# A change to a kernel

A Trainium2 kernel in raw Bass. Each change is traced through the code before it is run; then its result is given, and at the end why.

## The inputs

From the reference program:

~~~python
D_MODEL = 1024
BATCH = 1
SEQ = 256
DEPTH = 2
DEC_BATCH = 8
DEC_SEQ = 1
PAST_LEN = 2048
PAGE_SIZE = 128
N_LAYERS_A = (DEPTH + 1) // 2
N_LAYERS_B = DEPTH // 2
DN_HEADS = 8
DN_DK = 128
DN_DV = 128
DN_QK_W = DN_HEADS * DN_DK
DN_V_W = DN_HEADS * DN_DV
CONV_WIDTH = 4
CONV_CH = 2 * DN_QK_W + DN_V_W
CHUNK = 64
POOL_WINDOWS = (2, 4, 8, 16)
POOL_GROUPS = len(POOL_WINDOWS)
POOL_W = D_MODEL
POOL_GW = POOL_W // POOL_GROUPS
POOL_BUF = max(POOL_WINDOWS) - 1
N_MEM = 256
X_HEADS = 4
X_DH = 128
X_W = X_HEADS * X_DH
D_FF = 2816
N_EXPERTS = 8
TOP_K = 2
D_FF_EXPERT = 3584
A_IN_W = CONV_CH + DN_V_W + 2 * DN_HEADS + X_W
A_MIX_W = DN_V_W + X_W
B_IN_W = POOL_W + X_W
B_MIX_W = POOL_W + X_W
EPS = 1e-6
kernel_name = "hybrid_deltanet_pool_memxattn_decode_step"
_drawn_inputs = setup_inputs
def setup_inputs(seed: int = 0) -> dict:
    key = jax.random.key(seed)
    ks = iter(jax.random.split(key, 40))
    def nrm(shape, scale):
        return jax.random.normal(next(ks), shape, jnp.float32) * scale
    def gain(shape):
        return 1.0 + nrm(shape, 0.1)
    na, nb = N_LAYERS_A, N_LAYERS_B
    return {
        'x_prompt': nrm((BATCH, SEQ, D_MODEL), 1.0),
        'x_sample': nrm((DEC_BATCH, DEC_SEQ, D_MODEL), 1.0),
        'state_dn': nrm((na, DEC_BATCH, DN_HEADS, DN_DK, DN_DV), 0.1),
        'state_dn_conv': nrm((na, DEC_BATCH, CONV_WIDTH - 1, CONV_CH), 1.0),
        'state_pool': nrm((nb, DEC_BATCH, POOL_BUF, POOL_W), 1.0),
        'cache_mem_k': nrm((DEPTH, DEC_BATCH, N_MEM, X_HEADS, X_DH), 1.0),
        'cache_mem_v': nrm((DEPTH, DEC_BATCH, N_MEM, X_HEADS, X_DH), 1.0),
        'mem_prompt': nrm((BATCH, N_MEM, D_MODEL), 1.0),
        'a_norm1': gain((na, D_MODEL)),
        'a_w_in': nrm((na, D_MODEL, A_IN_W), D_MODEL ** -0.5),
        'a_conv_w': nrm((na, CONV_WIDTH, CONV_CH), CONV_WIDTH ** -0.5),
        'a_a_log': jnp.log(jax.random.uniform(next(ks), (na, DN_HEADS), jnp.float32, 1.0, 16.0)),
        'a_dt_bias': -4.0 + nrm((na, DN_HEADS), 0.5),
        'a_o_norm': gain((na, DN_DV)),
        'a_w_out': nrm((na, A_MIX_W, D_MODEL), A_MIX_W ** -0.5),
        'a_norm2': gain((na, D_MODEL)),
        'a_ffn_wi': nrm((na, D_MODEL, 2 * D_FF), D_MODEL ** -0.5),
        'a_ffn_wo': nrm((na, D_FF, D_MODEL), D_FF ** -0.5),
        'b_norm1': gain((nb, D_MODEL)),
        'b_w_in': nrm((nb, D_MODEL, B_IN_W), D_MODEL ** -0.5),
        'b_pool_w': nrm((nb, POOL_GROUPS, POOL_GW, POOL_GW), POOL_GW ** -0.5),
        'b_pool_scale': gain((nb, POOL_W)),
        'b_w_out': nrm((nb, B_MIX_W, D_MODEL), B_MIX_W ** -0.5),
        'b_norm2': gain((nb, D_MODEL)),
        'b_router': nrm((nb, D_MODEL, N_EXPERTS), D_MODEL ** -0.5),
        'b_moe_wi': nrm((nb, N_EXPERTS, D_MODEL, 2 * D_FF_EXPERT), D_MODEL ** -0.5),
        'b_moe_wo': nrm((nb, N_EXPERTS, D_FF_EXPERT, D_MODEL), D_FF_EXPERT ** -0.5),
        'm_norm': gain((DEPTH, D_MODEL)),
        'm_w_k': nrm((DEPTH, D_MODEL, X_W), D_MODEL ** -0.5),
        'm_w_v': nrm((DEPTH, D_MODEL, X_W), D_MODEL ** -0.5),
        'final_norm': gain((D_MODEL,)),
    }
def setup_inputs(seed=0):
    import zlib
    import numpy as np
    out = dict(_drawn_inputs(seed))
    spreads = {}
    factors = {}
    for name, (base, spread) in spreads.items():
        noise = np.random.default_rng([zlib.crc32(name.encode()), seed]).standard_normal(out[name].shape)
        drawn = base * np.exp(spread * noise) if base else spread * noise
        out[name] = __import__('jax').numpy.asarray(drawn.astype(out[name].dtype))
    for name, factor in factors.items():
        out[name] = (out[name] * factor).astype(out[name].dtype)
    return out
~~~

## The kernel

This version passes the check below. Parts that the changes do not touch are left out, as marked.

~~~python
from contextlib import ExitStack
import numpy as np
import concourse.bass as bass
from concourse import mybir
F32 = mybir.dt.float32
F32R = mybir.dt.float32r
I32 = mybir.dt.int32
ALU = mybir.AluOpType
ACT = mybir.ActivationFunctionType
AX = mybir.AxisListType.X
P = 128
D = 1024
KD = D // P
# ... lines 14 to 23 left out
NM = 256
MT = NM // P
# ... lines 26 to 28 left out
FT = FF // P
# ... lines 30 to 38 left out
DCH = 2048
DRAW = 2
DSET = 2
ARENA = DRAW * DCH + DSET * 2 * DCH
WREG = 28672
FQ = FE // 8
UCH = 4 * FQ
XCH = 2 * D
NUP, NDOWN = 4 * KD, KE // 2
PERX = NUP + NDOWN
RUP, RDOWN = WREG // UCH, WREG // XCH
RSTART = WREG // 2
assert RUP * UCH == WREG and RDOWN * XCH == WREG and NUP % RUP == 0 and NDOWN == RDOWN
# ... lines 52 to 58 stand in the diff
         ("wo", 16, FT // 2 * P, True), ("b_in", 6, 2048, True), ("vc1", 1, 2048, False), ("b_out", 8, 12 * P, True)]
POOL_ORDER = [6, 7, 4, 5, 2, 3, 0, 1]
A_BANK = [4, 5, 6, 7] + [6, 7] * 16
B_BANK = A_BANK[:12]
AQ, AZ = 4, 28
NU = KD + 2
SUM_BANK = {2: 7, 3: 2}
# ... lines 66 to 68 left out
OUT_NEED = [2, 3, 4, 5, 6, 6, 6, 6, 7, 8, 9, 10]
# ... lines 70 to 74 left out
HALVED = [n for n, (kind, _) in enumerate(DENSE) if SPLIT[kind]]
TURN = {n: q for q, n in enumerate(HALVED)}
RUN = {n: ("mkv", "a_in").count(k) or 2 * ("a_out", "wi", "wo", "b_in").count(k) or 3 for n, (k, _) in enumerate(DENSE)}
# ... lines 78 to 89 left out
def build(nc, ins, outs):
    ctx = ExitStack()
    with ctx:
# ... lines 93 to 108 left out
        sb("weights", WREG + 32)
# ... lines 110 to 112 left out
        draw = [ring[:, i * DCH:(i + 1) * DCH] for i in range(DRAW)]
        dhi = [at(f"dhi{i}", DRAW * DCH + 2 * i * DCH, DCH, F32R) for i in range(DSET)]
        dlo = [at(f"dlo{i}", DRAW * DCH + (2 * i + 1) * DCH, DCH, F32R) for i in range(DSET)]
        PP = [ctx.enter_context(nc.psum_tensor(f"PP{i}", [P, 1024], F32)) for i in range(4)]
        def bank(b):
            return PP[b // 2][:, (b % 2) * 512:(b % 2) * 512 + 512]
# ... lines 119 to 132 left out
        state = ring[:, DRAW * DCH:DRAW * DCH + DBH * P]
        assert DBH * P == DSET * 2 * DCH
        memh = [at(f"memh{i}", arena + 4096 * i, 2048, F32R) for i in range(2)]
        meml = [at(f"meml{i}", arena + 4096 * i + 2048, 2048, F32R) for i in range(2)]
# ... lines 137 to 166 left out
        memT = cut(gen, 1056, KD * NM).rearrange("p (k t) -> p k t", k=KD)
# ... lines 168 to 171 left out
        rsm, rtok, itok = cut(gen, SC + 7640, NM), cut(gen, SC + 7896, MT), cut(gen, SC + 7900, MT)
# ... lines 173 to 274 left out
        chunk_loaded = [sem(f"chunk_loaded{i}") for i in range(RUP)]
        slot_loaded = [sem(f"slot_loaded{i}") for i in range(DRAW)]
        names = {}
        def s(name):
            if name not in names:
                names[name] = sem(name)
            return names[name]
        block = ctx.enter_context(nc.Block())
        def read_by(n):
            kind, i = DENSE[n]
            return {"mkv": ("mkv_mm", 2 * (i + 1)), "a_in": ("ain_mm", 2 * (i + 1)),
# ... lines 286 to 292 stand in the diff
            return dhi[q % DSET][:, 0:w], dlo[q % DSET][:, 0:w]
        def dense_high(a, n):
            x, q = arrived(a, n), TURN[n]
            if q >= DSET:
                name, count = read_by(HALVED[q - DSET])
                a.wait_ge(s(name), count)
            a.activation(halves(n)[0], x, ACT.Copy).then_inc(s("d_hi"), 1)
        def dense_low(v, n):
            v.wait_ge(s("d_hi"), TURN[n] + 1)
            high, low = halves(n)
            v.tensor_tensor(low, draw[n % DRAW][:, 0:WIDTH[DENSE[n][0]]], high.bitcast(F32), ALU.subtract)\
                .then_inc(s("d_lo"), 1)
# ... lines 305 to 316 left out
        def new_state(v, r):
            for g in range(4):
                v.wait_ge(s("sd_outer"), 4 * r + g + 1)
                for q in range(4):
                    n = 16 * r + 4 * q + g
                    sl = state[:, n * P:(n + 1) * P]
                    ins_ = v.scalar_tensor_tensor(out=sl, in0=sl, scalar=sgb[:, n:n + 1], in1=bank(4 + g)[:, q * P:(q + 1) * P],
                                                  op0=ALU.mult, op1=ALU.add)
                ins_.then_inc(s("state_new"), 1)
# ... lines 326 to 340 stand in the diff
                if (kind, i) == ("a_in", 2):
                    cached("kc0", 0, 0)
                    cached("kc0", 1, 1)
                if (kind, i) == ("a_in", 3):
                    sp.wait_ge(s("mkv_mm"), 16)
                    cached("kc0", 2, 2)
# ... lines 347 to 360 left out
                if (kind, i) == ("a_out", 0):
                    sp.wait_ge(s("ain_mm"), 36)
                    for x in range(4):
                        sl = slice(x * DCH, (x + 1) * DCH)
                        sp.dma_start(state[:, sl], ins["state"][x]).then_inc(s("state_loaded"), 16)
# ... lines 366 to 369 left out
                if (kind, i) == ("b_in", 4):
                    sp.wait_ge(s("wo_mm"), 2 * KD)
                    for x in range(4):
                        sp.dma_start(cache_of(x), ins["kc1"][x]).then_inc(chunk_loaded[x], 16)
                if (kind, i) == ("b_out", 0):
                    for x in range(4):
                        sp.wait_ge(s("cache_mm"), 9 + x)
                        sp.dma_start(cache_of(x), ins["vc1"][x] if x else ins["pool"][0]).then_inc(chunk_loaded[x], 16)
                if n >= DRAW:
                    old = n - DRAW
                    name, count = ("d_lo", TURN[old] + 1) if SPLIT[DENSE[old][0]] else read_by(old)
                    sp.wait_ge(s(name), count)
                sp.dma_start(draw[n % DRAW][:, 0:WIDTH[kind]], ins[kind][i]).then_inc(slot_loaded[n % DRAW], 16)
            def load_up(e, c):
                sp.dma_start(up_of(c), ins["w_up"][bass.ds(e * NUP + c, 1)].rearrange("a p n -> p (a n)"))\
                    .then_inc(chunk_loaded[UP_SEM[c % RUP]], 16)
            def load_down(e, j):
                sp.dma_start(down_of(j), ins["w_down"][bass.ds(e * NDOWN + j, 1)].rearrange("a p n -> p (a n)"))\
                    .then_inc(chunk_loaded[j], 16)
# ... lines 389 to 402 left out
            for c in range(RUP):
                if c == 1:
                    sp.wait_ge(s("att_o"), 4)
                    sp.dma_start(grow2, ins["grow2"]).then_inc(s("consts_loaded"), 16)
# ... lines 407 to 412 left out
            sp.dma_start(gfin, ins["gfin"]).then_inc(s("consts_loaded"), 16)
# ... lines 414 to 437 left out
        def _(pool):
# ... lines 439 to 462 left out
            for i in range(4):
                pool.wait_ge(s("state_new"), 4 * (i + 1))
                pool.dma_start(outs["state"][i], state[:, i * DCH:(i + 1) * DCH]).then_inc(s(f"state_stored{i // 2}"), 16)
# ... lines 466 to 469 left out
            pool.dma_start(poolbuf, ins["poolbuf"]).then_inc(s("poolbuf_loaded"), 16)
# ... lines 471 to 506 left out
        def _(a):
# ... lines 508 to 514 left out
            def high(dst, src, n, tiles, ready):
                for k in tiles:
                    ready(k)
                    a.activation(dst[:, k * n:(k + 1) * n], src[:, k, :], ACT.Copy).then_inc(s("m_hi"), 1)
            def next_high(n):
                q = TURN[n] + DSET
                if q < len(HALVED) and RUN[HALVED[q]] == RUN[n]:
# ... lines 522 to 549 stand in the diff
            root(rt[:, 0:T], bank(3)[:, 0:T]).then_inc(s("norm_rt"), 1)
            next_high(4)
            high(uh[0], u, T, range(2), lambda k: a.wait_ge(s("norm_u"), k + 3))
            next_high(5)
            high(uh[0], u, T, range(2, KD), lambda k: a.wait_ge(s("norm_u"), k + 3))
            next_high(6)
            next_high(7)
            a.wait_ge(s("logits_mm"), 1)
            a.wait_ge(s("zeroed"), 1)
            a.activation(gba[:, 0:2, :], bank(1)[:, 0:32].rearrange("p (t c) -> p t c", t=2), ACT.Copy).then_inc(s("gba_out"), 1)
            a.activation(gba[0:NS, 2, :], bank(1)[0:NS, 32:48], ACT.Copy).then_inc(s("gba_out"), 1)
# ... lines 561 to 568 left out
            def history(m0, m1):
                cb = convio[:, 0:576].rearrange("p (m b j) -> p m b j", m=CT, b=NS)
                for b in range(NS):
                    a.activation(smp[:, m0:m1, b, 0:CW - 1], cb[:, m0:m1, b, :], ACT.Copy).then_inc(s("conv_rows"), 1)
# ... lines 573 to 576 left out
            def sample_query(l):
                a.activation(q_diag[l].rearrange("p (x f) -> p x f", x=XH)[:, :, 0:NS * NS:NS + 1], cq[:, :, SEQ:T], ACT.Copy)\
                    .then_inc(s("sat_in"), 1)
            def prompt_exp(l, t):
                a.wait_ge(s("att_max"), 3 * l + t + 1)
                for x in range(XH):
                    a.activation(Pr[l][:, t * 1024 + x * NM:t * 1024 + (x + 1) * NM], PP[t][:, x * NM:(x + 1) * NM], ACT.Exp,
                                 bias=anm[:, t * 4 + x:t * 4 + x + 1], scale=P ** -0.5,
                                 accum_out=asum[:, t * 4 + x:t * 4 + x + 1]).then_inc(s("att_exp"), 1)
            def prompt_turned(l, t, src):
                a.wait_ge(s("att_tr"), 3 * l + t + 1)
                a.activation(PrT[l].rearrange("p (n t c) -> p n t c", t=2, c=P)[:, :, t, :],
                             src[:, :].rearrange("p (n c) -> p n c", c=P), ACT.Copy).then_inc(s("att_pt"), 1)
            def sample_exp(l, src):
                a.wait_ge(s("att_max"), 3 * l + 3)
                a.activation(P32[l], src[:, 0:NM], ACT.Exp, bias=anm[:, 0:1], scale=P ** -0.5,
                             accum_out=asum[:, 0:1]).then_inc(s("att_exp"), 1)
            def sample_weights(l, src):
                a.wait_ge(s("att_tr"), 3 * l + 3)
                a.activation(p_diag[l].rearrange("p (m f) -> p m f", m=MT * XH)[:, :, 0:NS * NS:NS + 1],
                             src[:, 0:MT * P].rearrange("p (m r) -> p m r", r=32)[:, :, 0:NS], ACT.Copy).then_inc(s("sat_in"), 1)
            def sample_out(l, src):
                a.wait_ge(s("cache_mm"), 8 * l + 8)
                a.activation(O32[l], src[:, 0:P], ACT.Copy).then_inc(s("sat_in"), 1)
            def a_evict(t):
                a.wait_ge(s("ain_mm"), t + 1)
                src = bank(A_BANK[t])
                if t < AQ:
                    a.activation(cq[:, t, :], src[:, 0:T], ACT.Copy).then_inc(s("ain_out"), 1)
                elif t < AZ:
# ... lines 607 to 609 left out
                    a.activation(pre[:, t - AQ, CW - 1:CW - 1 + SEQ], src[:, 0:SEQ], ACT.Copy)
                    a.activation(smp[:, t - AQ, :, CW - 1], src[:, SEQ:T], ACT.Copy).then_inc(s("ain_out"), 1)
# ... lines 612 to 623 left out
            for t in range(36):
# ... lines 625 to 627 left out
                if t % 2:
                    next_high(AT["a_in", t // 2])
# ... lines 630 to 639 left out
                if t == 14:
                    a.wait_ge(s("att_o"), 1)
                    a.activation(cat[:, H:H + XH, 0:SEQ], PP[0][:, :].rearrange("p (m c) -> p m c", m=XH), ACT.Copy)\
# ... lines 643 to 648 left out
                if t == 19:
                    a.wait_ge(s("att_o"), 2)
                    a.activation(cat[:, H:H + XH, SEQ:T], bank(5)[:, 0:P].rearrange("p (x r) -> p x r", r=32)[:, :, 0:NS],
                                 ACT.Copy).then_inc(s("att_cat"), 1)
# ... lines 653 to 668 left out
            a.activation(kqrow, bank(4)[:, 0:P], ACT.Copy).then_inc(s("sd_row"), 1)
            a.wait_ge(s("sd_rows"), 1)
            a.activation(krow, bank(6)[:, 0:P], ACT.Copy).then_inc(s("sd_row"), 1)
            def half(b, g):
                return b[:, g * 512:(g + 1) * 512]
            for lv in range(1, NLVL):
                for st in range(4):
                    a.wait_ge(s("dl_tt"), 4 * (lv - 1) + st + 1)
                    a.activation(half(Tb[st // 2], st % 2), bank(st), ACT.Copy).then_inc(s("dl_t"), 1)
                for st in range(4):
                    a.wait_ge(s("dl_xx"), 4 * (lv - 1) + st + 1)
                    a.activation(half(Xb[st // 2], st % 2), bank(st), ACT.Copy).then_inc(s("dl_x"), 1)
                if lv == 1:
                    a.wait_ge(s("sd_rows"), 2)
                    a.activation(urow, bank(6)[:, 0:P], ACT.Copy).then_inc(s("sd_row"), 1)
            def inverted(c):
                for g in range(2):
                    a.wait_ge(s("dl_uu"), 2 * c + g + 1)
                    a.activation(half(Tb[c], g), bank(2 * c + g), ACT.Copy).then_inc(s("dl_u"), 1)
            cat_h = cath[0].rearrange("p (k t) -> p k t", t=T)
            parts = (slice(0, P), slice(P, T))
# ... lines 690 to 699 left out
            a.activation(cat_h[:, H:H + XH, :], cat[:, H:H + XH, :], ACT.Copy).then_inc(s("m_hi"), 1)
            a.wait_ge(s("dl_o"), 1)
            a.activation(cat[:, 0:H, parts[0]], PP[3][:, :].rearrange("p (m c) -> p m c", m=H), ACT.Copy).then_inc(s("dl_cat"), 1)
# ... lines 703 to 707 left out
            a.activation(cat_h[:, 0:H, parts[0]], cat[:, 0:H, parts[0]], ACT.Copy).then_inc(s("m_hi"), 1)
            a.wait_ge(s("state_stored0"), 32)
            dense_high(a, AT["a_out", 0])
            a.wait_ge(s("dl_o"), 2)
            a.activation(cat[:, 0:H, SEQ - P:SEQ], PP[2][:, :].rearrange("p (m c) -> p m c", m=H), ACT.Copy).then_inc(s("dl_cat"), 1)
# ... lines 713 to 716 left out
            for i in range(2):
                a.wait_ge(s("on_done"), 2 + i)
                a.activation(cat_h[:, 4 * i:4 * i + 4, parts[1]], cat[:, 4 * i:4 * i + 4, parts[1]], ACT.Copy).then_inc(s("m_hi"), 1)
            a.wait_ge(s("state_stored1"), 32)
            dense_high(a, AT["a_out", 1])
            def residual_norm(i, last, b):
                for t in range(KD):
                    tiles_ = last(t)
                    for n in tiles_[:-1] if t == KD - 1 else tiles_:
                        next_high(n)
                    a.wait_ge(s("h_new"), (i - 2) * KD + t + 1)
                    a.activation(uh[i - 1][:, t * T:(t + 1) * T], h[:, t, :], ACT.Copy, scale=gains[:, b + t:b + t + 1])\
                        .then_inc(s("m_hi"), 1)
                    a.activation(sq[:, t * T:(t + 1) * T], h[:, t, :], ACT.Square).then_inc(s("norm_sq"), 1)
                next_high(tiles_[-1])
# ... lines 732 to 735 left out
            for f in range(FT):
# ... lines 737 to 740 left out
                next_high(AT["wi", f])
                a.wait_ge(s("wi_prod"), f + 1)
                a.activation(hidh[:, f * T:(f + 1) * T], hidf[f % 2], ACT.Copy).then_inc(s("hid_hi"), 1)
            residual_norm(3, lambda t: [AT["wo", 2 * t], AT["wo", 2 * t + 1]], GB1)
            cat_hb = cath[1].rearrange("p (k t) -> p k t", t=T)
            def pool_high(n):
                for q in range(2 * n, 2 * n + 2):
                    m = POOL_ORDER[q]
                    a.wait_ge(s("pm_mm"), q + 1)
                    a.activation(cat_hb[:, m, :], bank(POOL_BANK[q])[:, 0:T], ACT.Copy, scale=gains[:, GPS + m:GPS + m + 1])\
                        .then_inc(s("m_hi"), 1)
            next_high(AT["b_in", 0])
            next_high(AT["b_in", 1])
# ... lines 754 to 757 left out
            next_high(AT["b_in", 2])
            prompt_exp(1, 1)
            prompt_turned(1, 0, PP[0])
            next_high(AT["b_in", 3])
# ... lines 762 to 764 left out
            a.activation(cat_hb[:, H:H + XH, 0:SEQ], PP[0][:, :].rearrange("p (m c) -> p m c", m=XH), ACT.Copy).then_inc(s("m_hi"), 1)
            sample_weights(1, bank(5))
            dense_high(a, AT["b_out", 0])
            pool_high(0)
            pool_high(1)
            dense_high(a, AT["b_out", 1])
            sample_out(1, bank(4))
            a.wait_ge(s("att_o"), 4)
            a.activation(cat_hb[:, H:H + XH, SEQ:T], bank(5)[:, 0:P].rearrange("p (x r) -> p x r", r=32)[:, :, 0:NS], ACT.Copy)\
                .then_inc(s("m_hi"), 1)
# ... lines 775 to 780 left out
            for t in range(KD - DSET):
                next_high(AT["b_out", t])
                if t == 4:
                    a.wait_ge(s("xt_mm"), 4)
                    a.wait_ge(s("zeroed"), 5)
                    token_square(2, 0, slice(0, 512))
                    a.activation(home[2][0:NS, 0:512], bank(5)[0:NS, :], ACT.Copy).then_inc(s("xt_out"), 1)
            for t in range(2):
                token_square(t, 0, slice(0, 512))
            a.activation(troot[:, 0:1], epsc[:, 0:1], ACT.Sqrt)
            a.wait_ge(s("xt_mm"), KD)
            for t in range(2):
                token_square(t, 1, slice(512, D))
            token_square(2, 1, slice(0, 512)).then_inc(s("norm_sq"), 1)
            a.activation(home[2][0:NS, 512:D], bank(5)[0:NS, :], ACT.Copy).then_inc(s("xt_out"), 1)
# ... lines 796 to 798 left out
            for t in range(3):
                n = P if t < 2 else NS
                a.wait_ge(s("xt_tok"), t + 1)
                a.activation(turned_view(xth, t, n), by_quarters(t, n), ACT.Copy).then_inc(s("xt_hi"), 1)
            for t in range(2):
                a.activation(home[t], PP[t][:, :], ACT.Copy).then_inc(s("xt_out"), 1)
            a.wait_ge(s("gat_mm"), 1)
            a.activation(xs.rearrange("p (s k c) -> p s k c", s=SG, k=KD), gathered(PP[3]), ACT.Copy).then_inc(s("xt_out"), 1)
# ... lines 807 to 810 left out
            def expert(st, last):
# ... lines 812 to 817 left out
                if last:
                    a.wait_ge(s("pos_mm"), 2)
                    a.activation(spread[0:C, :], bank(0)[0:C, 0:384], ACT.Copy).then_inc(s("xt_hi"), 1)
                    a.activation(yroot[:, 0:1], epsc[:, 0:1], ACT.Sqrt)
                    for g in range(2):
                        a.wait_ge(s("y_part"), st * 2 + (g + 3))
                        a.activation(yth[0:C, g * 512:(g + 1) * 512], yslot[0:C, g * 512:(g + 1) * 512], ACT.Copy)\
# ... lines 825 to 835 left out
        def _(v):
# ... lines 837 to 841 left out
            m_lo = [0]
            def low(dst, high_, src, n, k):
                m_lo[0] += 1
                v.wait_ge(s("m_hi"), m_lo[0])
                v.tensor_tensor(dst[:, k * n:(k + 1) * n], src[:, k, :], high_[:, k * n:(k + 1) * n].bitcast(F32), ALU.subtract)\
                    .then_inc(s("m_lo"), 1)
            def next_low(n):
                q = TURN[n] + DSET
                if q < len(HALVED) and RUN[HALVED[q]] == RUN[n]:
                    dense_low(v, HALVED[q])
# ... lines 852 to 855 left out
                        ins_ = v.tensor_tensor(buf[:, k * n:(k + 1) * n], buf[:, k * n:(k + 1) * n], buf[:, (k - 1) * n:k * n], ALU.add)
                        if k < KD - 1:
                            link(ins_)
                        else:
                            ins_.then_inc(s("norm_u"), 1)
            def inverse_root(i, dst, n):
# ... lines 862 to 869 stand in the diff
                    v.scalar_tensor_tensor(out=meml[l][:, k * NM:(k + 1) * NM], in0=memT[:, k, :], scalar=gains[:, g:g + 1],
                                           in1=memh[l][:, k * NM:(k + 1) * NM].bitcast(F32), op0=ALU.mult, op1=ALU.subtract)\
                        .then_inc(s("m_lo"), 1)
            def memory_out(g):
                l, i = g // 8, g % 8
                v.wait_ge(s("mkv_mm"), g + 1)
                if i < 4:
                    v.tensor_tensor(mk[l][:, i * NM:(i + 1) * NM], bank(i)[:, 0:NM], rsm, ALU.mult).then_inc(s("mem_kv"), 1)
                else:
                    half, x = (i - 4) // 2, i % 2
# ... lines 880 to 905 stand in the diff
            next_low(3)
            memory_out(6)
            memory_out(7)
            def rows_a(k0, k1):
                for k in range(k0, k1):
                    v.scalar_tensor_tensor(out=u[:, k, :], in0=h[:, k, :], scalar=gains[:, GA1 + k:GA1 + k + 1],
# ... lines 912 to 914 left out
            next_low(4)
            memory_out(8)
            memory_out(9)
            rows_a(2, KD)
            next_low(5)
            memory_out(10)
            memory_out(11)
            for k in range(6):
                low(ul[0], uh[0], u, T, k)
            next_low(6)
            memory_out(12)
            memory_out(13)
# ... lines 927 to 931 left out
            memory_out(14)
            memory_out(15)
            next_low(7)
# ... lines 935 to 951 left out
            v.wait_ge(s("mkv_mm"), 16)
# ... lines 953 to 960 left out
            def prompt_share(l, t):
# ... lines 962 to 964 left out
                v.tensor_tensor(pt, pt, ars[:, 4 * t:4 * t + 4].unsqueeze(2).to_broadcast([P, XH, NM]), ALU.mult)\
                    .then_inc(s("att_p"), 1)
            def sample_max(l, src):
                v.wait_ge(s("cache_mm"), 8 * l + 4)
                link(v.reduce_max(amx[:, 0:1], src[:, 0:NM], AX))
# ... lines 970 to 994 left out
            for c in range(16):
# ... lines 996 to 1004 left out
                next_low(AT["a_in", c])
# ... lines 1006 to 1023 left out
            link(v.tensor_tensor(cdl, cgt[:, 0:16], cG, ALU.subtract))
# ... lines 1025 to 1066 left out
            def first_level(c):
                level_mask(0, c)
                v.wait_ge(s("dl_ml"), c + 1)
                for g in range(2):
                    v.tensor_tensor(heads(Ub[c])[:, 4 * g:4 * g + 4, :], ident.unsqueeze(1).to_broadcast([P, 4, P]),
                                    heads(MLb[c])[:, 4 * g:4 * g + 4, :], ALU.subtract).then_inc(s("dl_um"), 1)
# ... lines 1073 to 1118 left out
            def sample_rows():
# ... lines 1120 to 1124 left out
                link(v.tensor_tensor(u64, v64, t64, ALU.subtract))
# ... lines 1126 to 1139 left out
            for lv in range(1, NLVL):
# ... lines 1141 to 1150 left out
                for st in range(4):
                    v.wait_ge(s("dl_du"), 4 * (lv - 1) + st + 1)
                    u_half = Ub[st // 2][:, st % 2 * 512:(st % 2 + 1) * 512]
                    v.tensor_tensor(u_half, u_half, bank(st), ALU.subtract).then_inc(s("dl_um"), 1)
                if lv + 1 < NLVL:
                    level_mask(lv + 1, 1)
            parts = (slice(0, P), slice(P, T))
# ... lines 1158 to 1164 left out
            def cat_low(k0, k1, cols):
                m_lo[0] += 1
                v.wait_ge(s("m_hi"), m_lo[0])
                lo, hi = (b.rearrange("p (k t) -> p k t", t=T) for b in (catl[0], cath[0]))
                v.tensor_tensor(lo[:, k0:k1, cols], cat[:, k0:k1, cols], hi[:, k0:k1, cols].bitcast(F32), ALU.subtract)\
                    .then_inc(s("m_lo"), 1)
            v.wait_ge(s("dl_ds"), 1)
            v.tensor_copy(Sb, PP[2][:, :]).then_inc(s("S_done"), 1)
            cat_low(H, H + XH, slice(0, T))
            v.wait_ge(s("dl_ks"), 1)
            link(v.tensor_tensor(heads(Xb[1]), heads(PP[0][:, :]), per_head(1, cbeG), ALU.mult))
            v.tensor_tensor(Xb[1], vtok[1], Xb[1], ALU.subtract).then_inc(s("dl_r"), 1)
# ... lines 1177 to 1181 left out
            dense_low(v, AT["a_out", 0])
# ... lines 1183 to 1197 left out
            dense_low(v, AT["a_out", 1])
            v.wait_ge(s("kv_S_stored"), 80)
            def residual(name, chunks, banks, i, g):
                for t in range(KD):
                    for n in range(chunks * t, chunks * (t + 1) - 1):
                        next_low(AT[CHUNKS[name], n])
                    v.wait_ge(s(f"{name}_mm"), chunks * (t + 1))
                    v.tensor_tensor(h[:, t, :], h[:, t, :], bank(banks[t])[:, 0:T], ALU.add).then_inc(s("h_new"), 1)
                    if t < KD - 1:
                        next_low(AT[CHUNKS[name], chunks * (t + 1) - 1])
                    scaled(i, t, g)
                next_low(AT[CHUNKS[name], chunks * KD - 1])
            def scaled(i, t, g):
                m_lo[0] += 1
                v.wait_ge(s("m_hi"), m_lo[0])
                v.scalar_tensor_tensor(out=ul[i - 1][:, t * T:(t + 1) * T], in0=h[:, t, :], scalar=gains[:, g + t:g + t + 1],
                                       in1=uh[i - 1][:, t * T:(t + 1) * T].bitcast(F32), op0=ALU.mult, op1=ALU.subtract)\
                    .then_inc(s("m_lo"), 1)
# ... lines 1216 to 1224 left out
            def hidden_low(f):
                v.wait_ge(s("hid_hi"), f + 1)
                sl = slice(f * T, (f + 1) * T)
                v.tensor_tensor(hidl[:, sl], hidf[f % 2], hidh[:, sl].bitcast(F32), ALU.subtract).then_inc(s("hid_lo"), 1)
            for f in range(FT):
# ... lines 1230 to 1241 left out
                if f < FT - 1:
                    next_low(AT["wi", f])
            hidden_low(FT - 1)
            next_low(AT["wi", FT - 1])
# ... lines 1246 to 1276 left out
            def pool_less(n, m0, w, own_, frm):
# ... lines 1278 to 1280 left out
                v.scalar_tensor_tensor(out=out[:, :, 0:SEQ], in0=frm[:, :, PW:PW + SEQ], scalar=1.0 / w,
                                       in1=own_[:, :, PW:PW + SEQ], op0=ALU.mult, op1=ALU.subtract)
                fs, os = (b[:, :, PW + SEQ:PCOL].rearrange("p m (b j) -> p m b j", j=PW + 1)[:, :, :, PW] for b in (frm, own_))
                link(v.scalar_tensor_tensor(out=out[:, :, SEQ:T], in0=fs, scalar=1.0 / w, in1=os, op0=ALU.mult, op1=ALU.subtract))
# ... lines 1285 to 1288 left out
                v.tensor_tensor(out[:, :, 0:16], fx, own_[:, :, PW:PW + 16], ALU.subtract).then_inc(s("pool_d"), 1)
                v.wait_ge(s("pool_d"), n + 1)
            cat_hb, cat_lb = (b.rearrange("p (k t) -> p k t", t=T) for b in (cath[1], catl[1]))
            def attended_low(src, cols):
                m_lo[0] += 1
                v.wait_ge(s("m_hi"), m_lo[0])
                v.tensor_tensor(cat_lb[:, H:H + XH, cols], src, cat_hb[:, H:H + XH, cols].bitcast(F32), ALU.subtract)\
                    .then_inc(s("m_lo"), 1)
            def pool_low(n):
                for q in range(2 * n, 2 * n + 2):
                    m = POOL_ORDER[q]
                    m_lo[0] += 1
                    v.wait_ge(s("m_hi"), m_lo[0])
                    v.scalar_tensor_tensor(out=cat_lb[:, m, :], in0=bank(POOL_BANK[q])[:, 0:T], scalar=gains[:, GPS + m:GPS + m + 1],
                                           in1=cat_hb[:, m, :].bitcast(F32), op0=ALU.mult, op1=ALU.subtract).then_inc(s("m_lo"), 1)
            b_evict(0)
            b_evict(1)
            next_low(AT["b_in", 0])
            b_evict(2)
            b_evict(3)
            next_low(AT["b_in", 1])
# ... lines 1310 to 1314 left out
            next_low(AT["b_in", 2])
# ... lines 1316 to 1321 left out
            next_low(AT["b_in", 3])
            b_evict(8)
            pool_less(1, *pooled(1))
            attended_low(PP[0][:, :].rearrange("p (m c) -> p m c", m=XH), slice(0, SEQ))
# ... lines 1326 to 1328 left out
            dense_low(v, AT["b_out", 0])
# ... lines 1330 to 1333 left out
            attended_low(bank(5)[:, 0:P].rearrange("p (x r) -> p x r", r=32)[:, :, 0:NS], slice(SEQ, T))
            dense_low(v, AT["b_out", 1])
# ... lines 1336 to 1344 left out
            for t in range(KD):
                v.wait_ge(s("bout_mm"), t + 1)
                v.tensor_tensor(h[:, t, :], h[:, t, :], bank(OUT_BANK[t])[:, 0:T], ALU.add).then_inc(s("h_new"), 1)
                next_low(AT["b_out", t])
# ... lines 1349 to 1387 left out
            for t in range(3):
                n = P if t < 2 else NS
                v.wait_ge(s("xt_hi"), t + 1)
                v.tensor_tensor(turned_view(xtl, t, n), by_quarters(t, n), turned_view(xth, t, n).bitcast(F32), ALU.subtract).then_inc(s("xt_lo"), 1)
# ... lines 1392 to 1405 left out
            link(v.tensor_tensor(rr[1].rearrange("p (t e) -> p t e", t=3), lg, mx[:, 0:3].unsqueeze(2).to_broadcast([P, 3, E]),
                                 ALU.subtract))
# ... lines 1408 to 1429 left out
            link(v.tensor_tensor(first, sel, first, ALU.subtract))
# ... lines 1431 to 1438 left out
            def last_rows():
# ... lines 1440 to 1444 left out
                v.tensor_tensor(share, share, share_late, ALU.subtract)
# ... lines 1446 to 1458 left out
            def rows_out(st, last):
# ... lines 1460 to 1462 left out
                for h in range(2):
# ... lines 1464 to 1467 left out
                    if last:
# ... lines 1469 to 1471 left out
            def expert(st, last):
                for b in range(2):
# ... lines 1474 to 1485 left out
                    if last and not b:
                        last_rows()
                if last:
# ... lines 1489 to 1498 left out
                rows_out(st, last)
                if last:
                    for g in range(2):
                        v.wait_ge(s("xt_hi"), g + 5)
                        v.tensor_tensor(ytl[0:C, g * 512:(g + 1) * 512], yslot[0:C, g * 512:(g + 1) * 512],
                                        yth[0:C, g * 512:(g + 1) * 512].bitcast(F32), ALU.subtract).then_inc(s("xt_lo"), 1)
# ... lines 1505 to 1526 left out
        def _(t_):
# ... lines 1528 to 1531 left out
            def split_product(out, lhs, rhs, first, last):
                for i, (l, r) in enumerate(((0, 0), (0, 1), (1, 0))):
                    mm = pe.matmul(out, lhs[l], rhs[r], start=first and i == 0, stop=last and i == 2)
                return mm
            def weights(n, nk):
                pe.wait_ge(s("d_lo"), TURN[n] + 1)
                return [x.rearrange("p (k c) -> p k c", k=nk) for x in halves(n)]
            def tile(out, w, col, moving, n, ks, first=True, last=True, ready=None):
                for i, (kw, km) in enumerate(ks):
                    if ready is not None:
                        pe.wait_ge(s("m_lo"), ready(i))
                    mm = split_product(out, [x[:, kw, col:col + P] for x in w],
                                       [x[:, km * n:(km + 1) * n] for x in moving],
# ... lines 1545 to 1558 stand in the diff
                    for x in range(MT):
                        mm = pe.matmul(bank(7)[:, NM + x:NM + x + 1], acc[:, x * P:(x + 1) * P], ones[:, 0:1], start=True, stop=True)
                    mm.then_inc(s("norm_ss"), 1)
                if g == 7:
                    pe.wait_ge(s("norm_rt"), 1)
                if g == 9:
                    pe.wait_ge(s("mem_kv"), 4)
                    pe.wait_ge(s("norm_u"), 2)
                    pe.matmul(bank(3)[:, 0:T], ones[:, :], sq[:, (KD - 1) * T:KD * T], start=True, stop=True).then_inc(s("norm_ss"), 1)
                if g == 11:
                    pe.wait_ge(s("norm_rt"), 2)
# ... lines 1570 to 1579 stand in the diff
                        mm = split_product(bank(i)[:, 0:256], [y[:, k * NM + x * P:k * NM + (x + 1) * P] for y in (memh[l], meml[l])],
                                           [y[:, k, :] for y in w], k == 0, k == KD - 1)
                mm.then_inc(s("mkv_mm"), 1)
            pe.wait_ge(s("mem_kv"), 10)
            pe.wait_ge(s("consts_loaded"), 48)
            pe.wait_ge(s("norm_u"), NU)
            wb = wba[:, :].rearrange("p (k c) -> p k c", k=KD)
            for t in range(3):
                n = P if t < 2 else NS
                for k in range(KD):
                    mm = pe.matmul(bank(1)[0:n, 16 * t:16 * t + 16], u[:, k, t * P:t * P + n], wb[:, k, :],
# ... lines 1591 to 1597 stand in the diff
                for x in range(XH):
                    mm = pe.matmul(PP[t][:, x * NM:(x + 1) * NM], cq[:, x, t * P:(t + 1) * P],
                                   mk[l][:, x * NM:(x + 1) * NM], start=True, stop=True)
                mm.then_inc(s("att_mm"), 1)
            def turn_shares(l, t, out):
                pe.wait_ge(s("att_p"), 3 * l + t + 1)
# ... lines 1604 to 1613 left out
            def cached_scores(l, i, w, out):
                for b in range(2 * i, 2 * i + 2):
                    for x in range(XH):
                        at_, n = ((b % 2) * XH + x) * NM, NS if b else 32
                        mm = pe.matmul(out[32 * x:32 * x + n, 0:NM], q_diag[l][:, (x * NS + b) * NS:(x * NS + b) * NS + n],
                                       w[:, at_:at_ + NM], start=(b == 0), stop=(b == NS - 1))
# ... lines 1620 to 1637 left out
            def a_tile(t):
                w = weights(AT["a_in", t // 2], KD)
# ... lines 1640 to 1642 left out
            def from_idle(x, count):
                pe.wait_ge(chunk_loaded[4 + x], 16 * count)
# ... lines 1645 to 1715 left out
            def cols(c):
                return slice(c * P, (c + 1) * P)
            def head(x):
                return slice(x * P, (x + 1) * P)
# ... lines 1720 to 1867 left out
            pe.wait_ge(s("dl_cat"), 2)
            pe.wait_ge(s("on_done"), 1)
            for x in range(H):
                at_, r = 32 * (x % 4), x // 4
                mm = pe.matmul(bank(4 + x % 4)[:, r * (T - P):(r + 1) * (T - P)],
                               ident[at_:at_ + 32, at_ + r:at_ + r + 1].to_broadcast([32, P]),
# ... lines 1874 to 1880 stand in the diff
                if t == 0:
                    pe.wait_ge(s("head_rt"), 3)
                if t == 6:
                    pe.wait_ge(s("S_done"), 2)
                tile(bank((2 + t) % 8)[:, 0:T], w, 0, (cath[0], catl[0]), T, order,
                     ready=(lambda i: base_a + need[i]) if t == 0 else None).then_inc(s("aout_mm"), 1)
# ... lines 1887 to 1890 left out
            base_f = base_a + 4
            for f in range(FT):
                w = [x.rearrange("p k (g c) -> p k g c", g=2) for x in weights(AT["wi", f], KD)]
# ... lines 1894 to 1897 left out
                for g in range(2):
                    if f == 0:
                        pe.wait_ge(s("h_new"), KD - 1 + g)
                    mm = tile(bank(2 * (f % 4) + g)[:, 0:T], [x[:, :, g, :] for x in w], 0, (uh[1], ul[1]), T, square,
                              ready=(lambda i: base_f + i + 1) if f == 0 and g == 0 else None)
# ... lines 1903 to 1905 left out
            for t in range(KD):
                if t % 2 == 0:
                    pe.wait_ge(s("wi_prod"), min(FT, FT - 3 + t // 2))
                for half in range(2):
                    w = weights(AT["wo", 2 * t + half], FT // 2)
                    ks = [(k, half * (FT // 2) + k) for k in range(FT // 2)]
                    for i, (kw, km) in enumerate(ks):
                        if t == 0:
                            pe.wait_ge(s("hid_lo"), km + 1)
                        mm = split_product(bank((4 + t) % 8)[:, 0:T], [x[:, kw, :] for x in w],
# ... lines 1916 to 1918 left out
            def b_tile(t):
                w = weights(AT["b_in", t // 2], KD)
# ... lines 1921 to 1924 left out
                tile(bank(B_BANK[t])[:, 0:T], w, (t % 2) * P, (uh[2], ul[2]), T, square,
                     ready=(lambda i: base_b + i + 1) if t == 0 else None).then_inc(s("bin_mm"), 1)
            def in_ring(x, count):
                pe.wait_ge(chunk_loaded[x], 16 * count)
# ... lines 1929 to 1977 left out
            cached_values(1, 0, arrived(pe, AT["vc1", 0]), bank(4))
# ... lines 1979 to 1981 left out
            pe.wait_ge(s("m_lo"), base_o + 1)
# ... lines 1983 to 1985 left out
            pe.wait_ge(s("m_lo"), base_o + 3)
# ... lines 1987 to 1990 left out
            pe.wait_ge(s("m_lo"), base_o + 5)
            for t in range(KD):
                w = weights(AT["b_out", t], 12)
                if t >= 4:
                    pe.wait_ge(s("h_new"), 2 * KD + t - 1)
                tile(bank(OUT_BANK[t])[:, 0:T], w, 0, (cath[1], catl[1]), T, [(k, k) for k in OUT_ORDER],
                     ready=(lambda i: base_o + OUT_NEED[i]) if t == 0 else None).then_inc(s("bout_mm"), 1)
# ... lines 1998 to 2014 left out
            pe.wait_ge(chunk_loaded[0], 16 * EARLIER[0] + 16)
# ... lines 2016 to 2030 left out
            def landed(st, i, lap):
                pe.wait_ge(chunk_loaded[i], st * (16 * LOADS[i]) + 16 * (EARLIER[i] + lap + 1))
            def expert(st, last):
# ... lines 2034 to 2067 left out
                if last:
# ... lines 2069 to 2095 left out
def kernel(**inputs):
# ... lines 2097 to 2118 left out
    J, I = i[:, None], i[None, :]
# ... lines 2120 to 2130 left out
    arrays = {
        "x": fm(np.concatenate([f["x_prompt"][0], f["x_sample"][:, 0]], axis=0)),
        "mem": fm(f["mem_prompt"][0]),
# ... lines 2134 to 2142 left out
        "mkv": np.concatenate([tiles(f[n][l], 256) for l in range(2) for n in ("m_w_k", "m_w_v")]),
# ... lines 2144 to 2153 left out
    for l in range(2):
        arrays[f"kc{l}"] = kc[l].reshape(4, 2, NM, XH, P).transpose(0, 4, 1, 3, 2).reshape(4, P, -1)
        arrays[f"vc{l}"] = vc[l].reshape(4, 2, MT, P, XH * P).transpose(0, 3, 1, 2, 4).reshape(4, P, -1)
    shapes = {"y": (T, D), "S": (P, 1024), "conv": (P, 648), "pool": (P, 8 * 135), "mk": (2, P, 1024),
              "mv": (2, P, 1024), "state": (4, P, DCH)}
    nc = bacc.Bacc("TRN2", target_bir_lowering=False, num_devices=1)
    ins = {}
    sent = {}
    for name, a in arrays.items():
        a = np.ascontiguousarray(a)
        sent[f"in_{name}"] = a
        ins[name] = nc.dram_tensor(f"in_{name}", a.shape, F32, kind="ExternalInput").ap()
    outs = {n: nc.dram_tensor(f"out_{n}", sh, F32, kind="ExternalOutput").ap() for n, sh in shapes.items()}
    build(nc, ins, outs)
# ... lines 2168 to 2170 left out
    S = o["S"].reshape(P, H, P).transpose(1, 0, 2)[None, None]
    cv = o["conv"].reshape(P, CT, 27).transpose(2, 1, 0).reshape(27, CT * P)
    pl = o["pool"].reshape(P, KD, 135).transpose(2, 1, 0).reshape(135, D)
    mk = o["mk"].reshape(2, P, XH, NM).transpose(0, 3, 2, 1)[:, None]
    mv = o["mv"].reshape(2, P, MT, XH, P).transpose(0, 2, 1, 3, 4).reshape(2, 1, NM, XH, P)
# ... lines 2176 to 2179 left out
~~~

## The check

Each version is built for the chip and then run in the instruction-level simulator with its race detector on. The run must end, and the outputs must be finite and agree with the reference within bounds. A version can fail by a data race, a semaphore race, a deadlock, NaN or inf, wrong values, a read of memory that it has not written, or a refusal by the build. The simulator fills memory that was never written with NaN and refuses most reads of bytes that still belong to an earlier tile.

## Change 1, to the kernel above

~~~diff
--- before.py
+++ after.py
@@ -52,7 +52,9 @@
 assert RSTART % UCH == 0 and RSTART % XCH == 0
 UP_SEM = [0, 1, 2, 3, 4, 5, 6, 14, 7, 8, 9, 10, 11, 12, 13, 15]
 LOADS = [3] * RDOWN + [2] * (RUP - RDOWN)
-EARLIER = [2, 2, 2, 2, 3, 3, 2] + [0] * 9
+EARLIER = [2, 2, 2, 2, 3, 3, 2] + [2] * 4 + [0] * 5
+PIECE, PIECES = 2, 4
+PIECEW = PIECE * 256
 NLVL = 7
 KINDS = [("mkv", 8, 2048, True), ("a_in", 18, 2048, True),
          ("a_out", 8, 12 * P, True), ("wi", 22, 2048, True),
@@ -286,7 +288,7 @@
                     "a_out": ("aout_mm", i + 1), "wi": ("wi_mm", i + 1), "wo": ("wo_mm", i + 1),
                     "b_in": ("bin_mm", 2 * (i + 1)), "vc1": ("cache_mm", 13), "b_out": ("bout_mm", i + 1)}[kind]
         def arrived(eng, n):
-            eng.wait_ge(slot_loaded[n % DRAW], 16 * (n // DRAW + 1))
+            eng.wait_ge(slot_loaded[n % DRAW], 16 * ((n + 1) // DRAW))
             return draw[n % DRAW][:, 0:WIDTH[DENSE[n][0]]]
         def halves(n):
             q, w = TURN[n], WIDTH[DENSE[n][0]]
@@ -326,15 +328,21 @@
         @block.sync
         def _(sp):
             sp.dma_start(gains[:, :], ins["gains"]).then_inc(s("memory_loaded"), 16)
+            for x in range(PIECES):
+                sl = slice(PIECEW * x, PIECEW * (x + 1))
+                sp.dma_start(draw[0][:, sl], ins["mkv"][0][:, sl]).then_inc(chunk_loaded[7 + x], 16)
+                sp.dma_start(memT[:, PIECE * x:PIECE * (x + 1), :], ins["mem"][:, sl].rearrange("p (k t) -> p k t", k=PIECE))\
+                    .then_inc(chunk_loaded[7 + x], 16)
             for n, (kind, i) in enumerate(DENSE):
-                if n == 1:
-                    sp.dma_start(memT, ins["mem"].rearrange("p (k t) -> p k t", k=KD)).then_inc(s("memory_loaded"), 16)
-                if n == 2:
+                if n == 0:
+                    continue
+                if n == 3:
                     sp.dma_start(hbuf[:, :], ins["x"]).then_inc(s("x_loaded"), 16)
+                if n == 4:
                     sp.dma_start(consts[:, :], ins["consts"]).then_inc(s("consts_loaded"), 16)
                     sp.dma_start(router[:, :], ins["router"]).then_inc(s("consts_loaded"), 16)
                     sp.dma_start(wba[:, :], ins["wba"]).then_inc(s("consts_loaded"), 16)
-                if n == 2:
+                if n == 4:
                     sp.dma_start(convio[:, 0:576], ins["convbuf"]).then_inc(s("convbuf_loaded"), 16)
                 def cached(kind_, x, home_):
                     sp.dma_start(idle[home_], ins[kind_][x]).then_inc(chunk_loaded[4 + home_], 16)
@@ -522,28 +530,33 @@
                     dense_high(a, HALVED[q])
             def root(dst, src):
                 return a.activation(dst, src, ACT.Sqrt, bias=epsc[:, 0:1], scale=1.0 / D)
-            def memory_high(l):
-                for k in range(KD):
+            def memory_high(l, ks=range(KD)):
+                for k in ks:
                     g = (GM0, GM1)[l] + k
                     a.activation(memh[l][:, k * NM:(k + 1) * NM], memT[:, k, :], ACT.Copy, scale=gains[:, g:g + 1]).then_inc(s("m_hi"), 1)
-            x = arrived(a, 0)
-            a.activation(halves(0)[0][:, 0:DCH // 2], x[:, 0:DCH // 2], ACT.Copy).then_inc(s("m_hi"), 1)
-            a.activation(halves(0)[0][:, DCH // 2:DCH], x[:, DCH // 2:DCH], ACT.Copy).then_inc(s("d_hi"), 1)
-            a.wait_ge(s("memory_loaded"), 32)
-            memory_high(0)
-            dense_high(a, 1)
+            a.wait_ge(s("memory_loaded"), 16)
+            for x in range(PIECES):
+                a.wait_ge(chunk_loaded[7 + x], 32)
+                sl = slice(PIECEW * x, PIECEW * (x + 1))
+                a.activation(halves(0)[0][:, sl], draw[0][:, sl], ACT.Copy).then_inc(s("m_hi" if x < PIECES - 1 else "d_hi"), 1)
+                memory_high(0, range(PIECE * x, PIECE * (x + 1)))
+            x = arrived(a, 1)
+            a.activation(halves(1)[0][:, 0:DCH // 2], x[:, 0:DCH // 2], ACT.Copy).then_inc(s("m_hi"), 1)
+            a.activation(halves(1)[0][:, DCH // 2:DCH], x[:, DCH // 2:DCH], ACT.Copy).then_inc(s("d_hi"), 1)
+            next_high(0)
             for k in range(KD):
                 a.activation(sqm[:, k * NM:(k + 1) * NM], memT[:, k, :], ACT.Square).then_inc(s("norm_sq"), 1)
-            next_high(0)
-            memory_high(1)
+            next_high(1)
             a.wait_ge(s("norm_ss"), 1)
             root(rt[:, 0:NM], bank(7)[:, 0:NM])
             root(rtok, bank(7)[:, NM:NM + MT]).then_inc(s("norm_rt"), 1)
+            memory_high(1)
+            next_high(2)
+            a.wait_ge(s("x_loaded"), 16)
             next_high(1)
             a.wait_ge(s("x_loaded"), 16)
             for k in range(KD):
                 a.activation(sq[:, k * T:(k + 1) * T], h[:, k, :], ACT.Square).then_inc(s("norm_sq"), 1)
-            next_high(2)
             next_high(3)
             a.wait_ge(s("norm_rs"), 1)
             a.wait_ge(s("norm_ss"), 2)
@@ -862,8 +875,8 @@
                 v.wait_ge(s("norm_rt"), i + 1)
                 v.reciprocal(dst[:, 0:n], rt[:, 0:n]).then_inc(s("norm_rs"), 1)
                 v.wait_ge(s("norm_rs"), i + 1)
-            def memory_low(l):
-                for k in range(KD):
+            def memory_low(l, ks=range(KD)):
+                for k in ks:
                     g = (GM0, GM1)[l] + k
                     m_lo[0] += 1
                     v.wait_ge(s("m_hi"), m_lo[0])
@@ -880,26 +893,33 @@
                     v.tensor_scalar(mv[l][:, x * 512 + half * 256:x * 512 + half * 256 + 256], bank(i)[:, 0:256],
                                     itok[:, x:x + 1], None, ALU.mult).then_inc(s("mem_kv"), 1)
             v.memset(gba, 0.0).then_inc(s("zeroed"), 1)
-            m_lo[0] += 1
-            v.wait_ge(s("m_hi"), 1)
-            v.tensor_tensor(halves(0)[1][:, 0:DCH // 2], draw[0][:, 0:DCH // 2], halves(0)[0][:, 0:DCH // 2].bitcast(F32), ALU.subtract)\
-                .then_inc(s("m_lo"), 1)
-            v.wait_ge(s("d_hi"), 1)
-            v.tensor_tensor(halves(0)[1][:, DCH // 2:DCH], draw[0][:, DCH // 2:DCH], halves(0)[0][:, DCH // 2:DCH].bitcast(F32),
-                            ALU.subtract).then_inc(s("d_lo"), 1)
-            v.wait_ge(s("memory_loaded"), 32)
-            memory_low(0)
-            dense_low(v, 1)
+            def part_low(n, sl, last):
+                if last:
+                    v.wait_ge(s("d_hi"), TURN[n] + 1)
+                else:
+                    m_lo[0] += 1
+                    v.wait_ge(s("m_hi"), m_lo[0])
+                high, low_ = halves(n)
+                v.tensor_tensor(low_[:, sl], draw[n][:, sl], high[:, sl].bitcast(F32), ALU.subtract)\
+                    .then_inc(s("d_lo" if last else "m_lo"), 1)
+            v.wait_ge(s("memory_loaded"), 16)
+            for x in range(PIECES):
+                part_low(0, slice(PIECEW * x, PIECEW * (x + 1)), x == PIECES - 1)
+                memory_low(0, range(PIECE * x, PIECE * (x + 1)))
+            part_low(1, slice(0, DCH // 2), False)
+            part_low(1, slice(DCH // 2, DCH), True)
+            next_low(0)
             add_squares(sqm, 0, NM)
-            next_low(0)
-            memory_low(1)
             next_low(1)
             v.wait_ge(s("norm_rt"), 1)
             v.reciprocal(itok, rtok)
             inverse_root(0, rsm, NM)
+            memory_low(1)
             for g in range(4):
                 memory_out(g)
             next_low(2)
+            memory_out(4)
+            memory_out(5)
             memory_out(4)
             memory_out(5)
             add_squares(sq, 1, T)
@@ -1545,14 +1565,24 @@
                                        first and i == 0, last and i == len(ks) - 1)
                 return mm
             square = [(k, k) for k in range(KD)]
-            def first_ready(k):
+            w = [x.rearrange("p (k c) -> p k c", k=KD) for x in halves(0)]
+            for k in range(KD):
+                if k == KD - PIECE:
+                    pe.wait_ge(s("d_lo"), 1)
+                pe.wait_ge(s("m_lo"), k // PIECE * (PIECE + 1) + k % PIECE + (2 if k < KD - PIECE else 1))
+                for g in range(2):
+                    mm = split_product(bank(g)[:, 0:NM], [x[:, k, g * P:(g + 1) * P] for x in w],
+                                       [x[:, k * NM:(k + 1) * NM] for x in (memh[0], meml[0])], k == 0, k == KD - 1)
+                    if k == KD - 1:
+                        mm.then_inc(s("mkv_mm"), 1)
+            def second_ready(k):
                 if k == KD // 2:
-                    pe.wait_ge(s("d_lo"), 1)
-                return k + 2
-            for g in range(16):
+                    pe.wait_ge(s("d_lo"), 2)
+                return KD + PIECES
+            for g in range(2, 16):
                 l, i = g // 8, g % 8
-                w = weights(g // 2, KD) if g else [x.rearrange("p (k c) -> p k c", k=KD) for x in halves(0)]
-                if g == 3:
+                w = weights(g // 2, KD) if g > 2 else [x.rearrange("p (k c) -> p k c", k=KD) for x in halves(1)]
+                if g == 5:
                     pe.wait_ge(s("norm_u"), 1)
                     acc = sqm[:, (KD - 1) * NM:KD * NM]
                     pe.matmul(bank(7)[:, 0:NM], ones[:, :], acc, start=True, stop=True)
@@ -1570,10 +1600,10 @@
                 if g >= 8:
                     pe.wait_ge(s("mem_kv"), g - 7)
                 if g == 8:
-                    pe.wait_ge(s("m_lo"), 2 * KD + 1)
+                    pe.wait_ge(s("m_lo"), 2 * KD + PIECES)
                 if i < 4:
                     mm = tile(bank(i)[:, 0:NM], w, (i % 2) * P, (memh[l], meml[l]), NM, square,
-                              ready=first_ready if g == 0 else None)
+                              ready=second_ready if g == 2 else None)
                 else:
                     x = i % 2
                     for k in range(KD):
@@ -1591,7 +1621,7 @@
                                    start=(k == 0), stop=(k == KD - 1))
             mm.then_inc(s("logits_mm"), 1)
             pe.wait_ge(s("mem_kv"), 16)
-            pe.wait_ge(s("m_lo"), 3 * KD + 1)
+            pe.wait_ge(s("m_lo"), 3 * KD + PIECES)
             def scores(l, t):
                 if l == 0 and t == 0:
                     pe.wait_ge(s("gba_out"), 2)
@@ -1874,7 +1904,7 @@
                                rs[at_:at_ + 32, P:T], start=True, stop=True)
             mm.then_inc(s("on_mm"), 1)
             order = [(k, k) for k in (*range(H, H + XH), *range(H))]
-            base_a = 3 * KD + 1
+            base_a = 3 * KD + PIECES
             need = [1] * XH + [3] * 4 + [4] * 4
             for t in range(KD):
                 w = weights(AT["a_out", t], 12)
~~~

### Trace

1. Hunks in order.
- EARLIER gives chunk_loaded 7 to 10 two earlier loads each, and adds PIECE=2, PIECES=4, PIECEW=512.
- `arrived` waits for 16*((n+1)//2) on slot_loaded[n%2].
- Sync loads draw[0] and memT in four pieces on chunk_loaded[7..10]. The DENSE loop skips n=0, and x and the consts move later.
- ScalarE: pieces of chunk 0 and memory_high(0), a split chunk 1, and a new order of next_high, memory_high(1) and root (semaphores m_hi, d_hi).
- VectorE: part_low, memory_low by pieces, memory_low(1) moved, and memory_out(4) and (5) added (semaphores m_lo, d_lo, mem_kv).
- TensorE: g=0 and 1 interleaved in banks 0 and 1, second_ready, the norm matmul at g=5, and bases of KD+PIECES.

2. Do the slot counts hold? n=0 no longer increments slot_loaded[0].
- n=2 brings slot 0 to 16, and the wait is 16*(3//2)=16. n=4 brings it to 32, and the wait is 32.
- n=1 gives 16, n=3 gives 32 and n=5 gives 48 on slot 1; the waits are 16, 32 and 48.
- The new formula is exact for both parities.

3. Piece loads: each chunk_loaded[7+x] receives 16 for draw[0] and 16 for memT, and ScalarE waits for 32, the full total. VectorE reads draw[0] and memT after m_hi or d_hi from ScalarE, which has itself waited. EARLIER of 2 for indices 7 to 10 matches these two increments in `16 * (EARLIER[i] + lap + 1)`.

4. The m_hi sequence on ScalarE: piece 0 gives 1 (weights), then 2, 3 (memory k=0, 1); piece 1 gives 4, then 5, 6; piece 2 gives 7, then 8, 9; piece 3 uses d_hi=1, then m_hi 10, 11; half of chunk 1 gives 12. VectorE takes the same order.
- TensorE waits at k=0 for 0+0+2=2, at k=1 for 3, at k=2 for 1*3+0+2=5, and at k=5 for 2*3+1+2=9.
- At k=6 it waits for d_lo 1 and m_lo 3*3+0+1=10, and at k=7 for 11.
- second_ready gives 12 and then d_lo 2. memory_low(1) ends at 20 = 2*KD+PIECES, and u ends at 28 = 3*KD+PIECES. These counts agree.

5. Is there a cycle at the start?
- TensorE completes g=0 and 1, so mkv_mm is 2. ScalarE `next_high(0)` is chunk 2 (q=2), which waits for mkv_mm 2 and slot 0 at 16. The load of chunk 2 waits for d_lo 1.
- `next_high(1)` is chunk 3 (q=3), with mkv_mm 4 and slot 1 at 32. The load of chunk 3 waits for d_lo 2.
- g=5 waits for norm_u 1. VectorE produces it after next_low(0), from norm_sq, which ScalarE increments after next_high(0).
- ScalarE then passes norm_ss 1, root, memory_high(1) and `next_high(2)`: chunk 4, mkv_mm 6, slot 0 at 32. The load of chunk 4 waits for d_lo 3. No cycle appears, so ScalarE gets past these lines.

6. Read the new ScalarE text as it will stand: `memory_high(1)`, `next_high(2)`, `a.wait_ge(s("x_loaded"), 16)`, and then the unchanged context lines `next_high(1)`, `a.wait_ge(s("x_loaded"), 16)`, the squares, `next_high(3)`. A `next_high(1)` was also added as `+ next_high(1)`... the leading marks need checking. The call before `a.wait_ge(s("norm_ss"), 1)` is the added `next_high(1)` after the squares of memT. The one after x_loaded is a context line and stays. So next_high(1) executes twice. Does anything inside it make the second call empty? `q = TURN[n] + DSET` is 3 and HALVED[3] is chunk 3 of the same RUN, so `dense_high(a, 3)` is issued again.

7. What does the second dense_high(3) touch, and what holds it?
- Its waits are slot_loaded[1] >= 32 and mkv_mm >= 4, both met already. It reads draw[1], writes dhi[3%2]=dhi[1] and increments d_hi.
- The preceding dense_high(4) has waited for mkv_mm 6, which covers g=4 and 5 only.
- TensorE at g=6 and 7 uses `weights(3, KD)`, which is halves(3), so it reads dhi[1] after d_lo 4. Those matmuls increment mkv_mm to 7 and 8.
- No wait on ScalarE before the second write asks for mkv_mm 7 or 8. No TensorE wait at g=6 covers the second write either: it needs d_lo 4, made from the first one, and at g=7 norm_rt 1, incremented before the second write. A write and a read of the same SBUF bytes are left unordered. Equal values do not order them.

8. The source side: sync issues chunk 5 into draw[1] after `d_lo` >= TURN[3]+1 = 4. VectorE reaches that in next_low(1), triggered by the first dense_high(3). The second dense_high(3) reads draw[1] with a wait for only 32, and the load of chunk 5 has no wait for that read. The DMA write and the ScalarE read are therefore unordered too, and chunk 5's data can enter dhi[1] under chunk 3's matmuls.

9. Consequence for d_hi: chunks 0, 1, 2, 3, 4 give 1 to 5, the repeat gives 6, and chunk 5 gives 7. VectorE's dense_low(5), in next_low(3), waits for d_hi 6 and is released by the repeat. It can subtract dhi[1] before chunk 5's high half is written there. Each later dense_low is likewise one increment early. The write of dhi[1] for chunk 5 and this read are another unordered pair.

10. VectorE repeats memory_out(4) and (5). mkv_mm 5 and 6 are long met, and the values in mv[0] are the same. mem_kv gains two, so TensorE's `mem_kv` 16 is met after memory_out(13) rather than (15), and waits g-7 at g=14 and 15 are loose. The d_lo waits may cover g=12 to 15, since next_low(4) and next_low(5) follow memory_out(4) to (11). Bank reuse beyond 16 depends partly on omitted lines. It is weaker evidence than step 7.

11. Weighing: the piece counts, slot counts and bases close. The repeated dense_high(3) does not. It meets TensorE's reads of dhi[1] and the DMA into draw[1] on every schedule with no ordering semaphore, early in the kernel. Wrong values could follow, but the race detector should meet the unordered pair first. The forecast is a data race.

Verdict before the run: it fails with a data race (chance of passing: 3 in 100).

### Result

The version failed with a data race.

~~~text
RaceCondition: Single-core race (core 0)
READ(ring_49) without proper synchronization with prior op WRITE(ring_49) that updates slot_loaded1 to 48, but this READ only waited on slot_loaded1 >= 32. The prior op is SDMA packets on HWDGE queue of SP (qSPDynamicHW) engines 0,1,2,3,4,5,6,7,8,9,10,11,12,13,14,15 (#18 on engine 0).
Prior Instruction I-103 :  SP DMACopy wait:S[d_lo]>=4 out=[dt.float32@ring_49_set+2048:[[28672, 128], [1, 2048]]] in=[dt.float32@in_mkv_set+1310720:[[2048, 128], [1, 2048]]] queue=qSPDynamicHW mode=Copy oob_is_err=True cce_op=AluOpType.bypass single_packet=False ant_dge_precooked=True  update:S[slot_loaded1]+=16
Current Instruction I-1763 : ACT Activation wait:S[mkv_mm]>=4 out=[dt.float32r@dhi1_51_set:[[2048, 128], [1, 2048]]] in=[dt.float32@ring_49_set+2048:[[28672, 128], [1, 2048]], 0, 1, 0] func=ActivationFunctionType.Copy  update:S[d_hi]++1
~~~

## Trying a fix

Steps 6 and 8 found it: I-1763 is the repeated `next_high(1)`, holding `slot_loaded1` >= 32 while I-103 raises it to 48 after `d_lo` >= 4. Remove that stale call and its spare wait, plus step 10's duplicate `memory_out(4)` and `memory_out(5)`.

~~~diff
--- before.py
+++ after.py
@@ -554,6 +554,4 @@
             next_high(2)
             a.wait_ge(s("x_loaded"), 16)
-            next_high(1)
-            a.wait_ge(s("x_loaded"), 16)
             for k in range(KD):
                 a.activation(sq[:, k * T:(k + 1) * T], h[:, k, :], ACT.Square).then_inc(s("norm_sq"), 1)
@@ -919,6 +917,4 @@
                 memory_out(g)
             next_low(2)
-            memory_out(4)
-            memory_out(5)
             memory_out(4)
             memory_out(5)
~~~

Each dense chunk now gets one high half and one low half, so `d_hi` and `d_lo` again advance by one per chunk and chunk 5 lands in `draw[1]` after chunk 3's only reader. `mem_kv` reaches 16 only after `memory_out(15)`. The earlier counts of `m_lo` close at 12, 20 and 28. What remains is a second fault in a left-out line, such as another user of `memory_loaded` or of the later-loaded `consts`; that seems unlikely. Chance of passing: 88 in 100.

The patched version passed the check.

The run confirms that the two hunks together pass; it was not run on a chip. The patch cures the fault and gives up none of the piecewise loading. No run tested the `memory_out` hunk alone, so that hunk is not proven. "chunk 3's only reader" is false: `dense_low` reads `draw[1]` too. "Each dense chunk" overreaches: `vc1` is not split. The word "again" does not fit `d_lo`, which advanced by one per split chunk in the failing version too; only `d_hi` had gained an increment.

## Why change 1 failed

The rule comes from the message and the code: a read must be ordered with the DMA that refills its bytes. The first call has that order, since chunk 5's load needs `d_lo` 4, whose low half waits for `d_hi` 4 from that call.

By the code a chip could be harmed too: chunk 5's data may reach `dhi[1]` while g=6 and 7 multiply chunk 3, and `dense_low` of chunk 5 is released one increment early.

The trace in hindsight. The forecast was right. Step 6 decided it by finding the repeated call, and step 8 reached the exact pair of the message.

Step 7: "covers g=4 and 5 only" is false; `mkv_mm` 6 covers g=0 to 5, though still not 6 or 7.

Step 10: "next_low(4) and next_low(5) follow memory_out(4) to (11)" is false. `next_low(4)` follows `memory_out` up to 7 and `next_low(5)` up to 9; 10 and 11 come after.

Its count stands: with the repeated pair, `mem_kv` reaches 16 after `memory_out(13)`. That step leaned on omitted lines, and neither run settles it. The patched version calls 4 and 5 once.

The pairs on `dhi[1]` in steps 7 and 9 follow from the code but are not in the message.

To carry over. When a diff reorders calls that refill a double buffer, write out the resulting call list with context lines included and check that each chunk is processed once, or that a repeat is ordered with the first call's write, with the next load of what it reads and with the readers of what it writes. A repeat passes its old waits and shifts every later count on the semaphore that it increments.
